# A change to a kernel

A Trainium2 kernel in Tile for eight cores. Each change is traced through the code before it is run; then its result is given, and at the end why.

## The inputs

From the reference program:

~~~python
D_MODEL = 1024
BATCH = 1
SEQ = 512
DEPTH = 1
HEAD_DIM = 64
N_META = 16
BLOCK_Q = 128
PAD = BLOCK_Q - N_META
SEG_BLOCKS = 8
SUB = 64
RWKV_HEADS = 6
SB_HEADS = 5
FOX_HEADS = 5
RWKV_W = RWKV_HEADS * HEAD_DIM
SB_W = SB_HEADS * HEAD_DIM
FOX_W = FOX_HEADS * HEAD_DIM
DECAY_RANK = 64
ICLR_RANK = 64
N_BRANCH = 3
SHIFT_W = 3 * RWKV_W + DECAY_RANK + ICLR_RANK
REST_W = 3 * SB_W + 3 * FOX_W + FOX_HEADS + N_BRANCH * D_MODEL
D_IN = SHIFT_W + REST_W
N_GROUPS = 4
EXPERTS_PER_GROUP = 4
N_EXPERTS = N_GROUPS * EXPERTS_PER_GROUP
TOP_K = 2
D_EXPERT = 256
NORM_EPS = 1e-6
RWKV_LN_EPS = 64e-5
NEG_INF = -1e30
kernel_name = "hybrid_rwkv7_stickbreak_fox_hiermoe"
~~~

## The kernel

This version passes the check below. Parts that the changes do not touch are left out, as marked.

~~~python
import numpy as np
import ml_dtypes
import concourse.bass as bass
from concourse import mybir
ALU = mybir.AluOpType
ACT = mybir.ActivationFunctionType
AXL = mybir.AxisListType
BF = mybir.dt.bfloat16
F16 = mybir.dt.float16
F32 = mybir.dt.float32
F32R = mybir.dt.float32r
MESH = ("core_a", "core_b", "hbm")
G8 = [list(range(8))]
EPS = 1e-6
LN_EPS = 64e-5
DBG = False
C_SLOT = 24
def input_shard_spec():
    return {}
def _consts():
    p = np.arange(128)[:, None]
    f = np.arange(128)[None, :]
    blocks = {}
    blocks["ident"] = (p == f)
    blocks["blk"] = (p // 64 == f // 64)
# ... lines 26 to 32 left out
    blocks["cum"] = np.concatenate([(p <= f), np.ones((128, 400))], axis=1)
# ... lines 34 to 36 left out
    off, cols, o = {}, [], 0
    for k, v in blocks.items():
        v = np.asarray(v, np.float32)
        off[k] = (o, o + v.shape[1])
        o += v.shape[1]
        cols.append(v)
    return np.concatenate(cols, axis=1).astype(ml_dtypes.bfloat16), off
def kernel(tc, ins, outs):
    nc = tc.nc
    V, S, PE, GP, SY = nc.vector, nc.scalar, nc.tensor, nc.gpsimd, nc.sync
# ... lines 47 to 50 left out
    pid = nc.partition_id()
    W = ins["w_in"]
    out = outs[0]
    cnp, coff = _consts()
    cdram = nc.inline_tensor(cnp, name="consts_bf")
    with tc.sbuf_pool(name="keep", bufs=1) as keep, tc.psum_pool(name="psum", bufs=1) as psum:
        def P1(shape, dt=F32, bufs=4):
            return psum.tile(shape, dt, name="p1", tag="p1", bufs=bufs)
        def table(i):
# ... lines 60 to 81 stand in the diff
        S.dma_start(out=xs[0][0:16, :], in_=ins["meta_tokens"][:, :])
        SY.dma_start(out=xs[0][16:128, :], in_=x2[0:112, :])
        S.dma_start(out=xs[1][:], in_=x2[112:240, :])
        SY.dma_start(out=xs[2][:], in_=x2[240:368, :])
        SY.dma_start(out=xs[3][:], in_=x2[368:496, :])
        SY.dma_start(out=xs[4][0:16, :], in_=x2[496:512, :])
        GP.dma_start(out=prow[8:16, :], in_=ins["norm2_g"][0].rearrange("(k p) -> k p", p=128))
        ident = C("ident")
        id32 = keep.tile([128, 128], F32, name="id32")
        blkr = keep.tile([128, 128], F32R, name="blkr")
        idh = keep.tile([128, 128], F16, name="idh")
# ... lines 93 to 99 stand in the diff
        GP.memset(epsb[:, 0:1], EPS)
# ... lines 101 to 111 stand in the diff
            S.activation(sq_junk[0:nt, :], xs[j][0:nt, :], ACT.Square, accum_out=ss[0:nt, j:j + 1])
            S.activation(rt[0:nt, j:j + 1], ss[0:nt, j:j + 1], ACT.Ln, bias=epsb[0:nt, 0:1], scale=1.0 / 1024)
            S.activation(rt[0:nt, j:j + 1], rt[0:nt, j:j + 1], ACT.Exp, scale=-0.5)
            V.tensor_scalar(dg[0:nt, j, 0, 0:nt], ident[0:nt, 0:nt], rt[0:nt, j:j + 1], None, op0=ALU.mult)
            V.scalar_tensor_tensor(dg[0:nt, j, 1, 0:nt], in0=ident[0:nt, 0:nt], scalar=rt[0:nt, j:j + 1], in1=dg[0:nt, j, 0, 0:nt], op0=ALU.mult, op1=ALU.subtract)
            if j == 0:
                ptp = P1([128, 16], BF)
                PE.transpose(ptp[:, 0:8], prow[0:8, :], ident[0:8, 0:8])
                V.tensor_copy(gcol[:, 0:8], ptp[:, 0:8])
            pt = P2([128, 8, 128])
            for k in range(8):
                for i in range(2):
                    PE.matmul(pt[:, k, 0:nt], lhsT=xs[j][0:nt, 128 * k:128 * k + 128], rhs=dg[0:nt, j, i, 0:nt], start=(i == 0), stop=(i == 1))
# ... lines 125 to 135 stand in the diff
                stg = pool.tile([128, 8, 128], BF, name="stg", tag="stg", bufs=3)
                SY.dma_start(out=stg[:], in_=W[0, :, bass.ds(pid * 128 + (3205 + 1024 * b), 128)].rearrange("(k p) c -> p k c", p=128))
                GP.tensor_copy(wgt[:, b], stg[:])
            SY.dma_start(out=xown[:], in_=x2[bass.ds(pid * 64, 64), :])
            SY.dma_start(out=wp[:, 0:3], in_=ins["w_p_rwkv"][0].rearrange("(r p) c -> p r c", p=128))
            SY.dma_start(out=wp[0:64, 3:8], in_=ins["w_p_sb"][0].rearrange("(r p) c -> p r c", p=64))
# ... lines 142 to 147 stand in the diff
        def ymine(rows, a, b):
            return pay[rows, a // 64:b // 64, 0:64]
        def tk(ap):
            return ap.rearrange("p (s f) -> p s f", f=64)
        def proj(wt):
            ps = P2([128, 2, 512])
            for h in range(2):
                for k in range(8):
                    PE.matmul(ps[:, h, 0:264], lhsT=wt[:, k, :], rhs=xT[:, k, 264 * h:264 * h + 264],
                              start=(k == 0), stop=(k == 7))
            return ps
        def gates():
            for b in range(3):
                ps = P1([128, 512])
# ... lines 162 to 174 stand in the diff
                cp(w_[:], stg[:])
            pr = T([128, 16], BF, "pr")
            wup = T([128, 128], BF, "wup")
            mu_ = ins["rwkv_mu"]
            hsl = bass.ds(rp * 128, 128)
            for i in range(3):
                GP.dma_start(out=pr[:, i:i + 1], in_=mu_[:, bass.ds(rp * 128 + 384 * i, 128)].rearrange("o p -> p o"))
            GP.dma_start(out=pr[:, 3:4], in_=mu_[:, 1152:1280].rearrange("o p -> p o"))
            GP.dma_start(out=wup[0:64, :], in_=ins["rwkv_w_up"][0][:, hsl])
            GP.dma_start(out=wup[64:128, :], in_=ins["rwkv_a_up"][0][:, hsl])
            rows = [ins[nm][:, hsl] for nm in ("rwkv_w0", "rwkv_a0")]
            rows += [ins[nm].rearrange("o h d -> o (h d)")[:, hsl] for nm in ("rwkv_k_k", "rwkv_k_a", "rwkv_r_k")]
# ... lines 187 to 193 left out
            pc = T([128, 11], F32, "pc")
            V.tensor_copy(pc[:], pr[:, 0:11])
            pd = T([128, 8], F32, "pd")
# ... lines 197 to 205 left out
            def shifted(nm, i, wt, dt=F32, width=576, lead=48):
                ps = proj(wt)
                tmp = pool.tile([128, 529], F32, name="tmp", tag="tmp", bufs=2)
                us = T([128, width], dt, "us_" + nm)
                GP.memset(tmp[:, 0:1], 0.0)
                GP.memset(us[:, 0:lead].bitcast(F32), 0.0)
                if width > lead + 528:
                    GP.memset(us[:, lead + 528:].bitcast(F32), 0.0)
                S.activation(half(tmp, 1), ps[:, :, 0:264], ACT.Copy, scale=pc[:, i:i + 1])
# ... lines 215 to 223 stand in the diff
            sq = pool.tile([128, 528], F32R, name="sq", tag="qa")
            S.activation(sq[:], uk[:, 48:576], ACT.Square, scale=pc[:, 6:7])
            psw = P2([128, 2, 512])
            for h in range(2):
                PE.matmul(psw[:, h, 0:264], lhsT=wup[0:64, :], rhs=wa2[0:64, 264 * h:264 * h + 264], start=True, stop=True)
            psa = P2([128, 2, 512])
# ... lines 230 to 232 left out
            sa = pool.tile([128, 576], F32, name="sa", tag="r2")
            GP.memset(ld[:, 0:48], 0.0)
            GP.memset(sa[:, 0:48], 0.0)
# ... lines 236 to 239 left out
            E = T([128, 9, 65], F32, "E")
# ... lines 241 to 252 left out
            S.activation(nrm[:], nrm[:], ACT.Exp, scale=-0.5)
            kk = pool.tile([128, 576], F32, name="kk", tag="r4")
            GP.memset(kk[:, 0:48], 0.0)
            V.scalar_tensor_tensor(kk[:, 48:576], in0=uk[:, 48:576], scalar=pc[:, 6:7], in1=nrm[:], op0=ALU.mult, op1=ALU.mult)
            dump("L", L[:]); dump("kk", kk[:]); dump("sa", sa[:])
            art = T([128, 9, 2, 64], F32R, "art")
            bkt = T([128, 9, 3, 64], F32R, "bkt")
            bkh = T([128, 9, 3, 64], F32R, "bkh")
            a16 = T([128, 9, 64], F16, "a16")
            V.scalar_tensor_tensor(art[:, :, 0, :], in0=c3(kk), scalar=-1.0, in1=E[:, :, 0:64], op0=ALU.mult, op1=ALU.mult)
            bv = pool.tile([128, 576], F32, name="bv", tag="qc")
            V.tensor_tensor(bv[:], in0=sa[:], in1=kk[:], op=ALU.mult)
# ... lines 265 to 284 stand in the diff
            BK = T([128, 9, 128], F32R, "BK")
            BKb = T([128, 9, 64], F16, "BKb")
            G5 = ((0, 5), (5, 9))
            groups = ((0, 3), (3, 6), (6, 9))
            GA = T([128, 9, 2, 64], F16, "GA")
# ... lines 290 to 305 stand in the diff
                for w in range(w0, w1):
                    PE.matmul(pv[:, w - w0, :], lhsT=uv[:, 64 * (w + 1):64 * (w + 1) + 128], rhs=idr[:], start=True, stop=True)
                a0, a1 = max(w0, 0), w1
                S.copy(UV[0:64, a0:a1, 64:128], pv[0:64, a0 - w0:a1 - w0, 64:128])
                b0, b1 = w0 + 1, min(w1 + 1, 9)
                S.copy(UV[64:128, b0:b1, 0:64], pv[64:128, b0 - 1 - w0:b1 - 1 - w0, 0:64])
# ... lines 312 to 328 stand in the diff
                for c in range(9):
                    for h in range(2):
                        PE.transpose(pa[H[h], c, :], a16[H[h], c, :], idh[H[h], H[h]])
                S.copy(X[:, :, 0:64], pa[:])
                for c0, c1 in G5:
                    n = c1 - c0
                    pz = P1([128, 5, 64])
                    for c in range(c0, c1):
# ... lines 337 to 359 stand in the diff
                    n = c1 - c0
                    Pn = pool.tile([128, 5, 64], F16, name="Pn", tag=f"Pn{g}", bufs=2)
                    pp_ = mm(n, Qc[g], Pc[g])
                    S.copy(Pn[:, 0:n], pp_)
                    if l < 5:
# ... lines 365 to 381 stand in the diff
                    c1 = min(c0 + 3, g1)
                    n = c1 - c0
                    pw = P1([128, 3, 128])
                    for c in range(c0, c1):
                        for h in range(2):
                            PE.matmul(pw[H[h], c - c0, :], lhsT=TTc[g][H[h], c - g0, :], rhs=X[H[h], c, :], start=True, stop=True)
                    S.copy(Wt[:, c0:c1, :], pw[:, 0:n, 0:64])
                    for h in range(2):
                        V.tensor_copy(UV[H[h], c0:c1, H[h]], pw[H[h], 0:n, 64:128])
# ... lines 391 to 394 left out
            for c0, c1 in G5:
                n = c1 - c0
                pm = P1([128, 5, 64])
                pq = P1([128, 5, 64])
                for c in range(c0, c1):
                    for h in range(2):
                        PE.matmul(pm[H[h], c - c0, :], lhsT=Wt[H[h], c, :], rhs=BKb[H[h], c, :], start=True, stop=True)
                        PE.matmul(pq[H[h], c - c0, :], lhsT=Wt[H[h], c, :], rhs=GRb[H[h], c, :], start=True, stop=True)
# ... lines 403 to 408 stand in the diff
                PE.matmul(pS[:], lhsT=BK[:, c, :], rhs=UV[:, c, :], start=True, stop=(c == 0))
                if c == 0:
                    S.copy(SS[:, 1, :], pS[:])
                else:
                    PE.matmul(pS[:], lhsT=MT[:, c, :], rhs=SS[:, c, :], start=False, stop=True)
                    V.scalar_tensor_tensor(SS[:, c + 1, :], in0=SS[:, c, :].bitcast(F32), scalar=E[:, c, 64:65], in1=pS[:], op0=ALU.mult, op1=ALU.add)
            Y = T([128, 512], F32R, "Y")
            Yf = Y[:].bitcast(F32)
            ysq = pool.tile([128, 512], F32R, name="ysq", tag="qa")
            mean = pool.tile([128, 512], F32, name="mean", tag="r1")
            msq = pool.tile([128, 512], F32, name="msq", tag="r3")
            var = pool.tile([128, 512], F32, name="var", tag="r2")
# ... lines 421 to 452 stand in the diff
            ap_ = nc.s_assert_within(pid, 3, 7, skip_runtime_bounds_check_because="this arm runs on cores 3 to 7 only")
# ... lines 454 to 460 stand in the diff
                cp(w_[:, :, 0:128], stg[:])
            stf = T([128, 8, 1], BF, "stf")
            SY.dma_start(out=stf[:], in_=W[0, :, bass.ds(ap_ + (3200 - 3), 1)].rearrange("(k p) c -> p k c", p=128))
            V.tensor_copy(wvv[:, :, 128:129], stf[:])
            pr = T([16, 128], BF, "pr")
            GP.memset(pr[:], 1.0)
            GP.dma_start(out=pr[0:1, 64:128], in_=ins["fox_q_g"][:, :])
            GP.dma_start(out=pr[1:2, 64:128], in_=ins["fox_k_g"][:, :])
            fbt = T([128, 1], BF, "fbt")
            GP.dma_start(out=fbt[:], in_=ins["fox_f_b"][0, bass.ds(ap_ - 3, 1)].partition_broadcast(128))
            load_late(pool)
            V.tensor_copy(blkr[:], C("blk"))
            pp = P1([128, 16], BF)
            PE.transpose(pp[:], pr[:], ident[0:16, 0:16])
            pc = T([128, 2], F32, "pc")
# ... lines 476 to 490 left out
            ps = proj(wkk)
# ... lines 492 to 579 left out
            def fox(t):
# ... lines 581 to 589 left out
                nm = pool.tile([128, 1], F32, name="nm", tag="nm", bufs=2)
# ... lines 591 to 622 left out
        for arm in tc.Switch(role, 2, arms):
            if arm == 0:
                with tc.sbuf_pool(name="arm_r", bufs=1) as pool:
                    rwkv_arm(pool)
            else:
                with tc.sbuf_pool(name="arm_a", bufs=1) as pool:
                    attn_arm(pool)
        dump("pay", pay[:])
        with tc.sbuf_pool(name="late", bufs=1) as late:
            def T(shape, dt, name):
                return late.tile(shape, dt, name=name)
            def alltoall(dst, src, pat):
                with tc.collective(replica_groups=G8, shared_outs=[dst], sems=1) as cc:
# ... lines 636 to 653 stand in the diff
                PE.transpose(px[:, k, :], xown[:, 128 * k:128 * k + 128], ident[0:64, 0:64])
            V.tensor_copy(xoT[:], px[:])
            pg2 = P1([128, 16], BF)
# ... lines 657 to 663 stand in the diff
            for b in range(3):
                S.activation(gt[:, b], mall[:, :, 64 + 64 * b:128 + 64 * b], ACT.Tanh, scale=0.5)
            tc.keep_in_program_order(table(6))
            pa = P1([128, 8, 64]); pbb = P1([128, 8, 64]); pcc = P1([128, 8, 64])
            for d in range(8):
                ds_ = slice(128 * d, 128 * d + 128)
                for r in range(3):
                    PE.matmul(pa[:, d, :], lhsT=wp[:, r, ds_], rhs=mall[:, r, 0:64], start=(r == 0), stop=(r == 2))
            for d in range(8):
                ds_ = slice(128 * d, 128 * d + 128)
                for r in range(3, 8):
                    PE.matmul(pbb[:, d, :], lhsT=wp[0:64, r, ds_], rhs=mall[0:64, r, 0:64], start=(r == 3), stop=(r == 7))
                    PE.matmul(pcc[:, d, :], lhsT=wp[64:128, r, ds_], rhs=mall[64:128, r, 0:64], start=(r == 3), stop=(r == 7))
            m1 = T([128, 8, 64], F32, "m1"); m2 = T([128, 8, 64], F32, "m2"); m3 = T([128, 8, 64], F32, "m3")
            mer = T([128, 8, 64], F16, "mer")
            V.scalar_tensor_tensor(m1[:], in0=gt[:, 0], scalar=1.0, in1=pa[:], op0=ALU.add, op1=ALU.mult)
            for q in (slice(0, 4), slice(4, 8)):
                V.scalar_tensor_tensor(m2[:, q], in0=gt[:, 1, q], scalar=1.0, in1=pbb[:, q], op0=ALU.add, op1=ALU.mult)
                V.scalar_tensor_tensor(m3[:, q], in0=gt[:, 2, q], scalar=1.0, in1=pcc[:, q], op0=ALU.add, op1=ALU.mult)
                GP.tensor_tensor(m1[:, q], in0=m1[:, q], in1=m2[:, q], op=ALU.add)
                V.tensor_tensor(mer[:, q], in0=m1[:, q], in1=m3[:, q], op=ALU.add)
            ph = P1([128, 8, 64])
            for d in range(8):
# ... lines 687 to 704 stand in the diff
            lg = T([64, 20], F32, "lg")
# ... lines 706 to 716 stand in the diff
            V.tensor_scalar(pen[:], lg[:, 0:4], ngm[:, 0:1], 0.0, op0=ALU.add, op1=ALU.is_lt)
            lem = T([64, 4, 4], F32, "lem")
            V.scalar_tensor_tensor(lem[:], in0=pen[:].unsqueeze(2).to_broadcast([64, 4, 4]), scalar=-1e30, in1=lg[:, 4:20].rearrange("p (g e) -> p g e", g=4), op0=ALU.mult, op1=ALU.add)
            lemf = lem[:].rearrange("p g e -> p (g e)")
            top = T([64, 8], F32, "top")
            V.max(top[:], lemf)
            is1 = T([64, 16], F32, "is1"); M = T([64, 16], BF, "M")
# ... lines 724 to 730 stand in the diff
            sel = T([64, 16, C_SLOT], F16, "sel")
            V.tensor_tensor(sel[:], in0=C("slot", slice(0, 64)).rearrange("p (e s) -> p e s", e=16), in1=posm[:].unsqueeze(2).to_broadcast([64, 16, C_SLOT]), op=ALU.is_equal)
            F2 = 2 * C_SLOT
            sd = T([128, 8, 8, F2], F16, "sd")
            for d in range(8):
                pd_ = P1([128, 8, F2])
                PE.matmul(pd_[:].rearrange("p a b -> p (a b)"), lhsT=tt[:, 128 * d:128 * d + 128], rhs=sel[:].rearrange("p e s -> p (e s)"), start=True, stop=True)
                (V.tensor_copy if d % 2 else S.copy)(sd[:, :, d, :], pd_[:])
            rd = T([128, 8, 8, F2], F16, "rd")
            alltoall(rd[:].rearrange("p r d f -> p r (d f)"), sd[:].rearrange("p r d f -> p r (d f)"), "R p S f -> S p R f")
            tc.keep_in_program_order(table(6))
# ... lines 742 to 752 left out
            cw = T([64, 16], F32, "cw")
            V.tensor_scalar(is1[:], lemf, top[:, 0:1], None, op0=ALU.is_equal)
            dw = T([64, 1], F32, "dw")
            V.tensor_tensor(dw[:], in0=w1[:], in1=w2[:], op=ALU.subtract)
            V.tensor_scalar(cw[:], M[:], w2[:, 0:1], None, op0=ALU.mult)
            V.scalar_tensor_tensor(cw[:], in0=is1[:], scalar=dw[:, 0:1], in1=cw[:], op0=ALU.mult, op1=ALU.add)
            dump("cw", cw[:])
            selw = T([64, 16, C_SLOT], F16, "selw")
            V.tensor_tensor(selw[:], in0=sel[:], in1=cw[:].unsqueeze(2).to_broadcast([64, 16, C_SLOT]), op=ALU.mult)
            KT = 4 * C_SLOT
            selT = T([KT, 4, 64], F16, "selT")
            pst = P1([KT, 4, 64], F16)
            for q in range(4):
# ... lines 766 to 782 stand in the diff
            yp = T([128, 8, 8, F2], BF, "yp")
            for d in range(8):
                py = P1([128, 2, 256])
                for e in range(2):
                    for i in range(2):
                        PE.matmul(py[:, e, 0:NT], lhsT=md[:, e, i, 128 * d:128 * d + 128], rhs=he[:, e, i, :], start=(i == 0), stop=(i == 1))
                (V.tensor_copy if d % 2 else S.copy)(
                    yp[:, :, d, :].rearrange("p s (e c) -> p e s c", e=2), py[:, :, 0:NT].rearrange("p e (s c) -> p e s c", s=8))
            yr = T([128, 8, 8, F2], BF, "yr")
            alltoall(yr[:], yp[:], "R p S d f -> S p d R f")
            ys = T([KT, 4, 1024], BF, "ys")
            of = T([64, 1024], BF, "of")
            for q in range(4):
                pk = P1([KT, 8, 128], BF)
# ... lines 797 to 812 stand in the diff
~~~

## The check

Each version is built for the chip and then run in the instruction-level simulator with its race detector on. The run must end, and the outputs must be finite and agree with the reference within bounds. A version can fail by a data race, a semaphore race, a deadlock, NaN or inf, wrong values, a read of memory that it has not written, or a refusal by the build. The simulator fills memory that was never written with NaN and refuses most reads of bytes that still belong to an earlier tile. Tile gives a tile its slot at its first write; tiles of one tag take their slots in the order in which the code first writes them, while other ready work may be reordered; a deadlock over slots is found when the kernel is built.

## Change 1, to the kernel above

~~~diff
--- before.py
+++ after.py
@@ -60,22 +60,26 @@
             ins_ = S.add_instruction(mybir.InstLoadActFuncSet(
                 act_func_set_id=i, name=nc.get_next_instruction_name(), engine=mybir.EngineType.Activation))
             return ins_
+        def warm(ps, n):
+            for _ in range(n):
+                PE.matmul(ps, lhsT=zer[:, 0:128], rhs=zer[:, 0:ps.free_size()], start=True, stop=True)
         def P2(shape, dt=F32):
             return psum.tile(shape, dt, name="p2", tag="p2", bufs=2)
         cb = keep.tile([128, cnp.shape[1]], BF, name="cb")
         def C(k, rows=slice(0, 128)):
             a, b = coff[k]
             return cb[rows, a:b]
+        zer = keep.tile([128, 512], BF, name="zer")
+        GP.memset(zer[:], 0.0)
+        warm(P1([128, 512])[:], 13)
         role = nc.snap((pid + 5) >> 3) if hasattr(nc, "snap") else (pid + 5) >> 3
         by_engine = {e: role for e in (mybir.EngineType.PE, mybir.EngineType.Activation, mybir.EngineType.DVE, mybir.EngineType.Pool, mybir.EngineType.SP)}
         arms = tc.switch_hint(by_engine, 2, "role")
         tc.keep_in_program_order(table(6))
         n_id = coff["gamask"][1]
-        xs = []
+        xall = keep.tile([128, 5, 1024], BF, name="xall")
+        xs = [xall[:, j] for j in range(5)]
         x2 = ins["x"][0]
-        for j in range(5):
-            t = keep.tile([128, 1024], BF, name=f"xs{j}")
-            xs.append(t)
         prow = keep.tile([16, 128], BF, name="prow")
         SY.dma_start(out=cb[:, 0:n_id], in_=cdram[:, 0:n_id])
         GP.dma_start(out=prow[0:8, :], in_=ins["norm1_g"][0].rearrange("(k p) -> k p", p=128))
@@ -93,7 +97,7 @@
         epsb = keep.tile([128, 2], F32, name="epsb")
         ss = keep.tile([128, 5], F32, name="ss")
         onesf = keep.tile([128, 2], F32, name="onesf")
-        onesb = keep.tile([64, 1], BF, name="onesb")
+        onesb = keep.tile([128, 1], BF, name="onesb")
         GP.memset(onesf[:], 1.0)
         GP.memset(onesb[:], 1.0)
         GP.memset(ss[:], 1.0)
@@ -101,11 +105,13 @@
         GP.memset(epsb[:, 1:2], LN_EPS)
         V.tensor_copy(idh[:], ident)
         GP.tensor_copy(id32[:], ident)
-        xT = keep.tile([128, 8, 640], F32R, name="xT")
+        xbig = keep.tile([128, 5120], F32R, name="xbig")
+        xT = xbig[:].rearrange("p (k t) -> p k t", k=8)
         GP.memset(xT[:, :, 528:640].bitcast(F32), 0.0)
         rt = keep.tile([128, 5], F32, name="rt")
         gcol = keep.tile([128, 16], F32, name="gcol")
-        sq_junk = keep.tile([128, 1024], BF, name="sq_junk")
+        wp = keep.tile([128, 8, 1024], BF, name="wp")
+        sq_junk = wp[:, 7, :]
         dg = keep.tile([128, 5, 2, 128], F16, name="dg")
         for j in range(5):
             nt = 128 if j < 4 else 16
@@ -125,11 +131,23 @@
             V.tensor_tensor(xT[:, :, 128 * j:128 * j + nt], in0=pt[:, :, 0:nt],
                             in1=gcol[:, 0:8].unsqueeze(2).to_broadcast([128, 8, nt]), op=ALU.mult)
         dump("xT", xT[:, :, 0:528].bitcast(F32))
-        wgt = keep.tile([128, 3, 8, 128], F32R, name="wgt")
-        wp = keep.tile([128, 8, 1024], BF, name="wp")
+        gbig = keep.tile([128, 3072], F32R, name="gbig")
+        wgt = gbig[:].rearrange("p (b k c) -> p b k c", b=3, k=8)
+        mg = xall[:].rearrange("p j c -> p (j c)")[:, 0:4096].rearrange("p (e k c) -> p e k c", e=2, k=8)
+        wout = xbig[:, 0:4096].bitcast(BF).rearrange("p (k c) -> p k c", k=8)
+        mu = [t_.bitcast(BF).rearrange("p (k c) -> p k c", k=8) for t_ in (xbig[:, 4096:5120], gbig[:, 2048:3072])]
+        md = gbig[:, 0:2048].bitcast(BF).rearrange("p (e k c) -> p e k c", e=2, k=2)
+        def load_moe():
+            SY.dma_start(out=wout, in_=ins["w_out"][0].rearrange("(k p) c -> p k c", p=128))
+            for e in range(2):
+                SY.dma_start(out=mg[:, e], in_=ins["moe_w_gate"][0, bass.ds(pid * 2 + e, 1)].rearrange("o (k p) c -> p (o k) c", p=128))
+                SY.dma_start(out=mu[e], in_=ins["moe_w_up"][0, bass.ds(pid * 2 + e, 1)].rearrange("o (k p) c -> p (o k) c", p=128))
+            for e in range(2):
+                SY.dma_start(out=md[:, e], in_=ins["moe_w_down"][0, bass.ds(pid * 2 + e, 1)].rearrange("o (k p) c -> p (o k) c", p=128))
         wr = keep.tile([128, 8, 20], BF, name="wr")
         rbias = keep.tile([64, 20], BF, name="rbias")
         xown = keep.tile([64, 1024], BF, name="xown")
+        g2row = keep.tile([64, 1024], BF, name="g2row")
         def load_late(pool):
             SY.dma_start(out=cb[:, n_id:], in_=cdram[:, n_id:])
             for b in range(3):
@@ -142,6 +160,7 @@
             SY.dma_start(out=wp[64:128, 3:8], in_=ins["w_p_fox"][0].rearrange("(r p) c -> p r c", p=64))
             SY.dma_start(out=wr[:, :, 0:4], in_=ins["moe_wg"][0].rearrange("(k p) c -> p k c", p=128))
             SY.dma_start(out=wr[:, :, 4:20], in_=ins["moe_we"][0].rearrange("(k p) c -> p k c", p=128))
+            SY.dma_start(out=g2row[:], in_=ins["norm2_g"][0].partition_broadcast(64))
             SY.dma_start(out=rbias[:, 0:4], in_=ins["moe_bg"][0].partition_broadcast(64))
             SY.dma_start(out=rbias[:, 4:20], in_=ins["moe_be"][0].partition_broadcast(64))
         pay = keep.tile([128, 8, 256], F16, name="pay")
@@ -162,13 +181,14 @@
                 for k in range(8):
                     PE.matmul(ps[:], lhsT=wgt[:, b, k, :], rhs=xT[:, k, 16:528], start=(k == 0), stop=(k == 7))
                 S.copy(pay[:, :, 64 + 64 * b:128 + 64 * b], tk(ps[:]))
+            load_moe()
         def rwkv_arm(pool):
             def T(shape, dt, name):
                 return pool.tile(shape, dt, name=name)
             rp = nc.s_assert_within(pid, 0, 2, skip_runtime_bounds_check_because="this arm runs on cores 0 to 2 only")
             wk = T([128, 8, 128], F32R, "wk"); wa = T([128, 8, 128], F32R, "wa")
             wrr = T([128, 8, 128], F32R, "wrr"); wv = T([128, 8, 128], F32R, "wv")
-            for w_, off, dyn, cp in ((wa, 1152, 0, V.tensor_copy), (wk, 384, 1, S.copy), (wrr, 0, 1, V.tensor_copy), (wv, 768, 1, S.copy)):
+            for w_, off, dyn, cp in ((wa, 1152, 0, S.copy), (wk, 384, 1, S.copy), (wrr, 0, 1, S.copy), (wv, 768, 1, S.copy)):
                 src = W[0, :, bass.ds(rp * 128 + off, 128)] if dyn else W[0, :, off:off + 128]
                 stg = pool.tile([128, 8, 128], BF, name="stg", tag="stg", bufs=3)
                 SY.dma_start(out=stg[:], in_=src.rearrange("(k p) c -> p k c", p=128))
@@ -215,9 +235,9 @@
                 V.scalar_tensor_tensor(half(us, lead), in0=ps[:, :, 0:264], scalar=pd[:, i:i + 1], in1=half(tmp), op0=ALU.mult, op1=ALU.add)
                 dump("us_" + nm, us[:].bitcast(F32))
                 return us
+            tc.keep_in_program_order(table(2))
             uw = shifted("wa", 3, wa)
             wa2 = T([128, 528], F16, "wa2")
-            tc.keep_in_program_order(table(2))
             S.activation(wa2[0:64, :], uw[0:64, 48:576], ACT.Tanh)
             V.tensor_copy(wa2[64:128, :], uw[64:128, 48:576])
             uk = shifted("k", 1, wk)
@@ -265,20 +285,16 @@
             V.tensor_tensor(bkt[:, :, 0, :], in0=c3(bv), in1=Gi[:], op=ALU.mult)
             S.copy(bkt[64:128, :, 2, :], bkt[64:128, :, 0, :].bitcast(F32))
             kp = T([128, 576], F32, "kp")
-            V.tensor_scalar(kp[:], sa[:], pc[:, 7:8], pd[:, 4:5], op0=ALU.mult, op1=ALU.add)
-            V.tensor_tensor(kp[:], in0=kp[:], in1=uk[:], op=ALU.mult)
+            GP.tensor_scalar(kp[:], sa[:], pc[:, 7:8], pd[:, 4:5], op0=ALU.mult, op1=ALU.add)
+            GP.tensor_tensor(kp[:], in0=kp[:], in1=uk[:], op=ALU.mult)
             V.tensor_tensor(bkt[:, :, 1, :], in0=c3(kp), in1=Gi[:], op=ALU.mult)
             ur = shifted("r", 0, wrr)
             GP.tensor_tensor(art[:, :, 1, :], in0=c3(ur), in1=E[:, :, 1:65], op=ALU.mult)
-            rk = T([128, 512], F32R, "rk")
-            rk0 = pool.tile([128, 512], F32, name="rk0", tag="qa")
-            GP.tensor_scalar(rk0[:], ur[:, 64:576], pc[:, 8:9], None, op0=ALU.mult)
-            GP.tensor_tensor(rk[:], in0=rk0[:], in1=kp[:, 64:576], op=ALU.mult)
             uv = shifted("v", 2, wv, F32R, 704, 112)
             gates()
             S.copy(a16[:], art[:, :, 0, :].bitcast(F32))
             for i in range(2):
-                V.tensor_tensor(bkh[:, :, i, :], in0=bkt[:, :, i, :].bitcast(F32), in1=E[:, :, 64:65].to_broadcast([128, 9, 64]), op=ALU.mult)
+                GP.tensor_tensor(bkh[:, :, i, :], in0=bkt[:, :, i, :].bitcast(F32), in1=E[:, :, 64:65].to_broadcast([128, 9, 64]), op=ALU.mult)
             S.copy(bkh[:, :, 2, :], bkh[:, :, 0, :].bitcast(F32))
             H = (slice(0, 64), slice(64, 128))
             UV = T([128, 9, 128], F32R, "UV")
@@ -290,16 +306,27 @@
             GR = T([128, 9, 2, 64], F32R, "GR")
             GRb = T([128, 9, 64], F16, "GRb")
             gm = C("gamask")
-            for c0, c1 in groups:
-                n = c1 - c0
-                for h in range(2):
-                    pg = P1([128, 3, 128])
-                    for c in range(c0, c1):
-                        PE.matmul(pg[:, c - c0, :], lhsT=bkt[H[h], c, h:h + 2, :].rearrange("p b t -> p (b t)"),
-                                  rhs=art[H[h], c].rearrange("p b t -> p (b t)"), start=True, stop=True)
-                    V.tensor_tensor(GA[:, c0:c1, h, :], in0=pg[:, :, 0:64], in1=gm[:, 0:64].unsqueeze(1).to_broadcast([128, n, 64]), op=ALU.mult)
-                    V.tensor_tensor(GR[:, c0:c1, h, :], in0=pg[:, :, 64:128], in1=gm[:, 64:128].unsqueeze(1).to_broadcast([128, n, 64]), op=ALU.mult)
-                    GP.tensor_copy(GRb[H[h], c0:c1], GR[H[h], c0:c1, h, :].bitcast(F32))
+            def gmat(out, c, h):
+                PE.matmul(out, lhsT=bkt[H[h], c, h:h + 2, :].rearrange("p b t -> p (b t)"),
+                          rhs=art[H[h], c].rearrange("p b t -> p (b t)"), start=True, stop=True)
+            gA = gm[:, 0:64].unsqueeze(1)
+            gR = gm[:, 64:128].unsqueeze(1)
+            pgs = []
+            for h in range(2):
+                pg = P2([128, 8, 128])
+                for c in range(8):
+                    gmat(pg[:, c, :], c, h)
+                pgs.append(pg)
+                V.tensor_tensor(GA[:, 0:8, h, :], in0=pg[:, :, 0:64], in1=gA.to_broadcast([128, 8, 64]), op=ALU.mult)
+            pg8 = P1([128, 2, 128])
+            for h in range(2):
+                gmat(pg8[:, h, :], 8, h)
+            V.tensor_tensor(GA[:, 8], in0=pg8[:, :, 0:64], in1=gA.to_broadcast([128, 2, 64]), op=ALU.mult)
+            for h in range(2):
+                V.tensor_tensor(GR[:, 0:8, h, :], in0=pgs[h][:, :, 64:128], in1=gR.to_broadcast([128, 8, 64]), op=ALU.mult)
+            V.tensor_tensor(GR[:, 8], in0=pg8[:, :, 64:128], in1=gR.to_broadcast([128, 2, 64]), op=ALU.mult)
+            for h in range(2):
+                GP.tensor_copy(GRb[H[h]], GR[H[h], :, h, :].bitcast(F32))
             VA = T([128, 9, 64], F16, "VA")
             for w0, w1 in ((-1, 3), (3, 7), (7, 9)):
                 pv = P1([128, 4, 128])
@@ -312,17 +339,14 @@
             for h in range(2):
                 GP.tensor_copy(VA[H[1 - h]], UV[H[1 - h], :, H[h]].bitcast(F32))
             P0 = T([128, 9, 64], F16, "P0")
-            Q0 = T([128, 9, 64], F16, "Q0")
             TT = T([128, 9, 64], F16, "TT")
-            for h in range(2):
-                GP.tensor_copy(Q0[H[h]], GA[H[h], :, h, 0:64])
             ppz = P1([128, 9, 64], F16)
             for c in range(9):
                 for h in range(2):
                     PE.transpose(ppz[H[h], c, :], GA[H[h], c, h, :], idh[H[h], H[h]])
             S.copy(P0[:], ppz[:])
             for h in range(2):
-                V.tensor_tensor(TT[H[h]], in0=GA[H[h], :, h, 0:64], in1=idh[H[h], H[h]].unsqueeze(1).to_broadcast([64, 9, 64]), op=ALU.add)
+                (GP if h else V).tensor_tensor(TT[H[h]], in0=GA[H[h], :, h, 0:64], in1=idh[H[h], H[h]].unsqueeze(1).to_broadcast([64, 9, 64]), op=ALU.add)
             X = T([128, 9, 128], F16, "X")
             def make_x():
                 pa = P1([128, 9, 64], F16)
@@ -337,23 +361,27 @@
                         for h in range(2):
                             PE.matmul(pz[H[h], c - c0, :], lhsT=GA[H[1 - h], c, h, :], rhs=VA[H[1 - h], c, :], start=True, stop=True)
                     S.copy(X[:, c0:c1, 64:128], pz[:, 0:n])
-            def make_bk():
-                for c0, c1 in ((0, 4), (4, 8), (8, 9)):
+            def make_bk(c0, c1):
+                if True:
                     pv = P1([128, 4, 128])
                     for c in range(c0, c1):
                         for h in range(2):
                             PE.matmul(pv[:, c - c0, H[h]], lhsT=bkh[:, c, h:h + 2, :].rearrange("p b t -> p (b t)"), rhs=idr[:, H[h]], start=True, stop=True)
                     S.copy(BK[:, c0:c1, :], pv[:, 0:c1 - c0, :])
                 for h in range(2):
-                    GP.tensor_copy(BKb[H[h]], BK[H[h], :, H[h]].bitcast(F32))
-            Pc = [P0[:, c0:c1] for c0, c1 in G5]
-            Qc = [Q0[:, c0:c1] for c0, c1 in G5]
+                    GP.tensor_copy(BKb[H[h], c0:c1], BK[H[h], c0:c1, H[h]].bitcast(F32))
+            def at(ap):
+                return lambda h, c: ap[H[h], c, :]
+            Pc = [at(P0[:, c0:c1]) for c0, c1 in G5]
+            Qc = [None, None]
             TTc = [TT[:, c0:c1] for c0, c1 in G5]
-            def mm(n, L_, R_):
+            Qc = [(lambda h, c, c0=c0: GA[H[h], c0 + c, h, :]) for c0, c1 in G5]
+            def mm(n, L_, R_, fill=0):
                 ps = P1([128, 5, 64])
+                warm(ps[:].rearrange("p a b -> p (a b)"), fill)
                 for c in range(n):
                     for h in range(2):
-                        PE.matmul(ps[H[h], c, :], lhsT=L_[H[h], c, :], rhs=R_[H[h], c, :], start=True, stop=True)
+                        PE.matmul(ps[H[h], c, :], lhsT=L_(h, c), rhs=R_(h, c), start=True, stop=True)
                 return ps[:, 0:n]
             for l in range(1, 6):
                 for g, (c0, c1) in enumerate(G5):
@@ -365,17 +393,17 @@
                         Qn = pool.tile([128, 5, 64], F16, name="Qn", tag=f"Qn{g}", bufs=2)
                         pq = mm(n, Pc[g], Qc[g])
                         (V.tensor_copy if g else S.copy)(Qn[:, 0:n], pq)
-                        Qc[g] = Qn[:, 0:n]
-                    Pc[g] = Pn[:, 0:n]
+                        Qc[g] = at(Qn[:, 0:n])
+                    Pc[g] = at(Pn[:, 0:n])
                 for g, (c0, c1) in enumerate(G5):
                     n = c1 - c0
                     TTn = pool.tile([128, 5, 64], F16, name="TTn", tag=f"TTn{g}", bufs=2)
-                    V.tensor_tensor(TTn[:, 0:n], in0=mm(n, Pc[g], TTc[g]), in1=TTc[g], op=ALU.add)
+                    V.tensor_tensor(TTn[:, 0:n], in0=mm(n, Pc[g], at(TTc[g]), 1), in1=TTc[g], op=ALU.add)
                     TTc[g] = TTn[:, 0:n]
                 if l == 1:
                     make_x()
-                if l == 2:
-                    make_bk()
+                elif l < 5:
+                    make_bk(3 * l - 6, 3 * l - 3)
             Wt = T([128, 9, 64], F16, "Wt")
             for g, (g0, g1) in enumerate(G5):
                 for c0 in range(g0, g1, 3):
@@ -403,6 +431,10 @@
                 for h in range(2):
                     S.copy(MT[H[h], c0:c1, H[h]], pm[H[h], 0:n])
                     V.tensor_tensor(QT[H[h], c0:c1, H[h]], in0=pq[H[h], 0:n], in1=art[H[h], c0:c1, 1, :].bitcast(F32), op=ALU.add)
+            rk = T([128, 512], F32R, "rk")
+            rk0 = pool.tile([128, 512], F32, name="rk0", tag="qa")
+            GP.tensor_scalar(rk0[:], ur[:, 64:576], pc[:, 8:9], None, op0=ALU.mult)
+            GP.tensor_tensor(rk[:], in0=rk0[:], in1=kp[:, 64:576], op=ALU.mult)
             SS = T([128, 9, 128], F32R, "SS")
             def scan(c):
                 pS = P1([128, 128])
@@ -421,32 +453,41 @@
             bo = pool.tile([128, 512], F32, name="bo", tag="r4")
             def finish_y(c0, c1):
                 u = slice(64 * (c0 - 1), 64 * (c1 - 1))
-                py = P1([128, 4, 128])
+                py = P1([128, 4, 128])[:, 0:c1 - c0]
                 for c in range(c0, c1):
                     PE.matmul(py[:, c - c0, :], lhsT=SS[:, c, :], rhs=QT[:, c, :], start=True, stop=False)
                     PE.matmul(py[:, c - c0, :].rearrange("p (h t) -> p h t", h=2), lhsT=UV[:, c, :], rhs=GR[:, c], start=False, stop=True)
                 for h in range(2):
                     S.copy(tk(Y[H[h], u]), py[H[h], :, H[h]])
+                yield
                 S.activation(ysq[:, u], Yf[:, u], ACT.Square)
-                pmu = P1([128, 2, 256])
+                pmu = P1([128, 2, 256])[:, :, 0:u.stop - u.start]
                 PE.matmul(pmu[:, 0], lhsT=blkr[:], rhs=Y[:, u], start=True, stop=True)
                 PE.matmul(pmu[:, 1], lhsT=blkr[:], rhs=rk[:, u], start=True, stop=True)
-                pe2 = P1([128, 256])
-                PE.matmul(pe2[:], lhsT=blkr[:], rhs=ysq[:, u], start=True, stop=True)
+                pe2 = P1([128, 256])[:, 0:u.stop - u.start]
+                PE.matmul(pe2, lhsT=blkr[:], rhs=ysq[:, u], start=True, stop=True)
                 S.activation(msq[:, u], pmu[:, 0], ACT.Square, scale=1.0 / 64)
                 V.scalar_tensor_tensor(mean[:, u], in0=pmu[:, 0], scalar=-1.0 / 64, in1=Yf[:, u], op0=ALU.mult, op1=ALU.add)
-                V.scalar_tensor_tensor(var[:, u], in0=pe2[:], scalar=1.0 / 64, in1=msq[:, u], op0=ALU.mult, op1=ALU.subtract)
+                V.scalar_tensor_tensor(var[:, u], in0=pe2, scalar=1.0 / 64, in1=msq[:, u], op0=ALU.mult, op1=ALU.subtract)
+                yield
                 S.activation(var[:, u], var[:, u], ACT.Ln, bias=epsb[:, 1:2])
                 S.activation(var[:, u], var[:, u], ACT.Exp, scale=-0.5)
+                yield
                 V.tensor_tensor(bo[:, u], in0=pmu[:, 1], in1=uv[:, 64 * c0 + 64:64 * c1 + 64].bitcast(F32), op=ALU.mult)
                 V.scalar_tensor_tensor(mean[:, u], in0=mean[:, u], scalar=pc[:, 9:10], in1=var[:, u], op0=ALU.mult, op1=ALU.mult)
                 V.scalar_tensor_tensor(ymine(slice(0, 128), u.start, u.stop), in0=tk(mean[:, u]), scalar=pc[:, 10:11], in1=tk(bo[:, u]), op0=ALU.add, op1=ALU.add)
             for c in range(5):
                 scan(c)
-            finish_y(1, 5)
+            first = finish_y(1, 5)
             for c in range(5, 8):
+                next(first)
                 scan(c)
-            finish_y(5, 9)
+            second = finish_y(5, 8)
+            next(first, None)
+            third = finish_y(8, 9)
+            for _ in range(4):
+                next(second, None)
+                next(third, None)
         def attn_arm(pool):
             def T(shape, dt, name):
                 return pool.tile(shape, dt, name=name)
@@ -454,7 +495,7 @@
             wq = T([128, 8, 128], F32R, "wq"); wkk = T([128, 8, 128], F32R, "wkk"); wvv = T([128, 8, 130], F32R, "wvv")
             GP.memset(wvv[:, :, 129:130].bitcast(F32), 0.0)
             base = ap_ * 64 - 192
-            for w_, o_, cp in ((wkk, 320, V.tensor_copy), (wq, 0, S.copy), (wvv, 640, V.tensor_copy)):
+            for w_, o_, cp in ((wkk, 320, S.copy), (wq, 0, S.copy), (wvv, 640, S.copy)):
                 stg = pool.tile([128, 8, 128], BF, name="stg", tag="stg", bufs=3)
                 SY.dma_start(out=stg[:, :, 0:64], in_=W[0, :, bass.ds(base + (1280 + o_), 64)].rearrange("(k p) c -> p k c", p=128))
                 SY.dma_start(out=stg[:, :, 64:128], in_=W[0, :, bass.ds(base + (2240 + o_), 64)].rearrange("(k p) c -> p k c", p=128))
@@ -636,18 +677,8 @@
                     (recv,) = cc.sems
                     inc = cc.remote_dma_broadcast_einops(dst, src, remote_sem=recv, rearrange=pat)
                     cc.wait_inc(recv, inc, acquire=[dst])
-            wout = T([128, 8, 1024], BF, "wout")
-            mg = late.tile([128, 2, 8, 256], BF, name="mg")
-            mu = late.tile([128, 2, 8, 256], BF, name="mu")
-            md = late.tile([128, 2, 2, 1024], BF, name="md")
             mall = T([128, 8, 256], F16, "mall")
             alltoall(mall[:], pay[:], "R p S f -> S p R f")
-            SY.dma_start(out=wout[:], in_=ins["w_out"][0].rearrange("(k p) c -> p k c", p=128))
-            for e in range(2):
-                SY.dma_start(out=mg[:, e], in_=ins["moe_w_gate"][0, bass.ds(pid * 2 + e, 1)].rearrange("o (k p) c -> p (o k) c", p=128))
-                SY.dma_start(out=mu[:, e], in_=ins["moe_w_up"][0, bass.ds(pid * 2 + e, 1)].rearrange("o (k p) c -> p (o k) c", p=128))
-            for e in range(2):
-                SY.dma_start(out=md[:, e], in_=ins["moe_w_down"][0, bass.ds(pid * 2 + e, 1)].rearrange("o (k p) c -> p (o k) c", p=128))
             xoT = T([128, 8, 64], F32, "xoT")
             px = P1([128, 8, 64], BF)
             for k in range(8):
@@ -657,7 +688,10 @@
             PE.transpose(pg2[:], prow[:], ident[0:16, 0:16])
             V.tensor_copy(gcol[:, 8:16], pg2[:, 8:16])
             wr32 = T([128, 8, 20], F32, "wr32")
-            V.tensor_copy(wr32[:], wr[:])
+            V.tensor_tensor(wr32[:], in0=wr[:], in1=gcol[:, 8:16].unsqueeze(2).to_broadcast([128, 8, 20]), op=ALU.mult)
+            wrs = T([128, 2, 8, 20], F16, "wrs")
+            V.tensor_copy(wrs[:, 0], wr32[:])
+            V.tensor_tensor(wrs[:, 1], in0=wr32[:], in1=wrs[:, 0], op=ALU.subtract)
             gt = T([128, 3, 8, 64], F32, "gt")
             S.copy(gt[:, 0, 0, 0:1], epsb[:, 0:1])
             tc.keep_in_program_order(table(18))
@@ -687,18 +721,23 @@
                 for r in range(8):
                     PE.matmul(ph[:, d, :], lhsT=wout[:, r, 128 * d:128 * d + 128], rhs=mer[:, r, :], start=(r == 0), stop=(r == 7))
             hT = T([128, 8, 64], F32, "hT")
-            hg = T([128, 8, 64], F32, "hg")
-            hsq = T([128, 8, 64], F32, "hsq")
+            hh_ = T([128, 2, 8, 64], F16, "hh_")
+            hsq = T([128, 8, 64], BF, "hsq")
             for q in (slice(0, 4), slice(4, 8)):
                 V.scalar_tensor_tensor(hT[:, q], in0=ph[:, q], scalar=0.5, in1=xoT[:, q], op0=ALU.mult, op1=ALU.add)
                 S.activation(hsq[:, q], hT[:, q], ACT.Square)
-                V.tensor_tensor(hg[:, q], in0=hT[:, q], in1=gcol[:, 8 + q.start:8 + q.stop].unsqueeze(2).to_broadcast([128, 4, 64]), op=ALU.mult)
+                V.tensor_copy(hh_[:, 0, q], hT[:, q])
+                V.tensor_tensor(hh_[:, 1, q], in0=hT[:, q], in1=hh_[:, 0, q], op=ALU.subtract)
             dump("hT", hT[:])
             pl_ = P1([64, 32])
+            ptt_ = P1([64, 8, 128], F16)
             for d in range(8):
-                PE.matmul(pl_[:, 20:21], lhsT=hsq[:, d, :], rhs=onesf[:, 0:1], start=(d == 0), stop=(d == 7))
+                PE.transpose(ptt_[:, d, :], hh_[:, 0, d, :], idh[:])
             for d in range(8):
-                PE.matmul(pl_[:, 0:20], lhsT=hg[:, d, :], rhs=wr32[:, d, :], start=(d == 0), stop=(d == 7))
+                PE.matmul(pl_[:, 20:21], lhsT=hsq[:, d, :], rhs=onesb[:], start=(d == 0), stop=(d == 7))
+            for i, j in ((0, 0), (1, 0), (0, 1)):
+                for d in range(8):
+                    PE.matmul(pl_[:, 0:20], lhsT=hh_[:, i, d, :], rhs=wrs[:, j, d, :], start=(i + j + d == 0), stop=(j == 1 and d == 7))
             rn = T([64, 1], F32, "rn")
             S.activation(rn[:], pl_[:, 20:21], ACT.Ln, scale=1.0 / 1024, bias=epsb[0:64, 0:1])
             S.activation(rn[:], rn[:], ACT.Exp, scale=-0.5)
@@ -706,11 +745,6 @@
             V.scalar_tensor_tensor(lg[:], in0=pl_[:, 0:20], scalar=rn[:, 0:1], in1=rbias[:], op0=ALU.mult, op1=ALU.add)
             dump("lg", lg[:])
             tt = T([64, 1024], F16, "tt")
-            for q in range(2):
-                ptt_ = P1([64, 4, 128])
-                for d in range(4):
-                    PE.transpose(ptt_[:, d, :], hg[:, 4 * q + d, :], id32[:])
-                S.activation(tt[:, 512 * q:512 * q + 512].rearrange("p (a b) -> p a b", a=4), ptt_[:], ACT.Copy, scale=rn[:, 0:1])
             ngm = T([64, 1], F32, "ngm")
             V.tensor_reduce(ngm[:], lg[:, 0:4], axis=AXL.X, op=ALU.max, negate=True)
             pen = T([64, 4], F32, "pen")
@@ -724,7 +758,8 @@
             V.tensor_scalar(M[:], lemf, top[:, 1:2], None, op0=ALU.is_ge)
             ppos = P1([64, 32])
             PE.matmul(ppos[:, 0:16], lhsT=C("sbmask", slice(0, 64))[:, 0:64], rhs=M[:], start=True, stop=True)
-            PE.matmul(ppos[0:1, 16:32], lhsT=onesb[:], rhs=M[:], start=True, stop=True)
+            PE.matmul(ppos[0:1, 16:32], lhsT=onesb[0:64], rhs=M[:], start=True, stop=True)
+            V.scalar_tensor_tensor(tt[:].rearrange("p (a b) -> p a b", a=8), in0=ptt_[:], scalar=rn[:, 0:1], in1=g2row[:].rearrange("p (a b) -> p a b", a=8), op0=ALU.mult, op1=ALU.mult)
             posm = T([64, 16], F32, "posm")
             V.scalar_tensor_tensor(posm[:], in0=M[:], scalar=-128.0, in1=ppos[:, 0:16], op0=ALU.mult, op1=ALU.add)
             NS = 16 * C_SLOT
@@ -766,17 +801,18 @@
                 PE.transpose(pst[:, q, :], selw[:, 4 * q:4 * q + 4, :].rearrange("p e s -> p (e s)"), idh[0:64, 0:64])
             V.tensor_copy(selT[:], pst[:])
             po = P2([64, 2, 512])
-            for d in range(8):
-                PE.matmul(po[:, d // 4, 128 * (d % 4):128 * (d % 4) + 128], lhsT=hT[:, d, :], rhs=id32[:], start=(d % 4 == 0), stop=False)
+            for i in range(2):
+                for d in range(8):
+                    PE.matmul(po[:, d // 4, 128 * (d % 4):128 * (d % 4) + 128], lhsT=hh_[:, i, d, :], rhs=idh[:], start=(i == 0 and d % 4 == 0), stop=False)
             NT = 8 * C_SLOT
             he = T([128, 2, 2, NT], BF, "he")
             for e in range(2):
                 es = slice(C_SLOT * e, C_SLOT * e + C_SLOT)
                 pg = P1([128, 2, 256]); pu = P1([128, 2, 256])
-                for ww, pp_ in ((mg, pg), (mu, pu)):
+                for ww, pp_ in ((mg[:, e], pg), (mu[e], pu)):
                     for j in range(2):
                         for d in range(8):
-                            PE.matmul(pp_[:, j, 0:NT], lhsT=ww[:, e, d, 128 * j:128 * j + 128], rhs=rd[:, :, d, es], start=(d == 0), stop=(d == 7))
+                            PE.matmul(pp_[:, j, 0:NT], lhsT=ww[:, d, 128 * j:128 * j + 128], rhs=rd[:, :, d, es], start=(d == 0), stop=(d == 7))
                 sg_ = late.tile([128, 2, NT], F32, name="sg_", tag="sg_", bufs=2)
                 S.activation(sg_[:], pg[:, :, 0:NT], ACT.Silu)
                 V.tensor_tensor(he[:, e], in0=pu[:, :, 0:NT], in1=sg_[:], op=ALU.mult)
@@ -797,16 +833,16 @@
                 for d in range(8):
                     PE.transpose(pk[:, d, :], yr[:, d, 2 * q:2 * q + 2, :].rearrange("p r f -> p (r f)"), ident)
                 (V.tensor_copy if q % 2 else S.copy)(ys[:, q, :], pk[:].rearrange("p a b -> p (a b)"))
+            fin = T([64, 2, 8, 512], BF, "fin")
             for hh in range(2):
                 for q in range(4):
                     PE.matmul(po[:, hh, :], lhsT=selT[:, q, :], rhs=ys[:, q, 512 * hh:512 * hh + 512], start=False, stop=(q == 3))
+                (V.tensor_copy if hh else S.copy)(of[:, 512 * hh:512 * hh + 512], po[:, hh, :])
             for hh in range(2):
-                (V.tensor_copy if hh else S.copy)(of[:, 512 * hh:512 * hh + 512], po[:, hh, :])
-            fin = T([64, 8, 1024], BF, "fin")
-            with tc.collective(replica_groups=G8, shared_outs=[fin[:]], sems=1) as cc:
-                (recv,) = cc.sems
-                inc = cc.remote_dma_broadcast_einops(fin[:], of[:], remote_sem=recv, repeat="R p f -> S p R f")
-                cc.wait_inc(recv, inc, acquire=[fin[:]])
+                with tc.collective(replica_groups=G8, shared_outs=[fin[:, hh]], sems=1) as cc:
+                    (recv,) = cc.sems
+                    inc = cc.remote_dma_broadcast_einops(fin[:, hh], of[:, 512 * hh:512 * hh + 512], remote_sem=recv, repeat="R p f -> S p R f")
+                    cc.wait_inc(recv, inc, acquire=[fin[:, hh]])
             for hh in range(2):
                 eng = SY if hh == 0 else S
-                eng.dma_start(out=out[0].rearrange("(r p) d -> p r d", p=64)[:, 4 * hh:4 * hh + 4, :], in_=fin[:, 4 * hh:4 * hh + 4, :])
+                eng.dma_start(out=out[0].rearrange("(r p) d -> p r d", p=64)[:, :, 512 * hh:512 * hh + 512], in_=fin[:, hh])
~~~

### Trace

1. The diff, hunk by hunk.
 - `warm`/`zer`: a [128,512] BF zero tile, and 13 matmuls into one P1 bank.
 - `xall` replaces five xs tiles.
 - `onesb` grows to 128 rows. `xT` becomes a view of `xbig`, and `sq_junk` a view of `wp[:, 7, :]`.
 - `gbig` holds `wgt`; `mg`, `wout`, `mu`, `md` become views of `xall`, `xbig`, `gbig`, filled by `load_moe` at the end of `gates`. `g2row` is new.
 - Casts move to `S.copy`; `table(2)` moves earlier; `kp` and `bkh` go to GP; `rk` moves later.
 - G matrices: two P2 tiles plus one P1 tile `pg8`.
 - Q0 is dropped, `mm` takes functions and a fill, and `make_bk` is called three times.
 - `finish_y` becomes a generator run for (1,5), (5,8), (8,9).
 - Late part: f16 split `hh_`/`wrs`, `ptt_`, `tt`, and `po` from two halves.
 - The last collective is split in two.

2. Warm matmuls. `GP.memset(zer[:], 0.0)` precedes `warm(P1([128, 512])[:], 13)`. The operands are lhsT [128,128] and rhs [128,512], with 512 fp32 output columns, which is one bank. In `mm`, the fill is 320 columns, and the real matmuls then start with `start=True` on their own outputs. The zero product is finite and is overwritten wherever it is read. Nothing is left open.

3. Overlays, in bytes. `xbig` has 5120 words. `wout` takes words 0..4095 = 8192 bf16 = 8*1024, and `mu[0]` takes 1024 words = 2048 bf16 = 8*256. `gbig` has 3072 words: `md` takes 2048 = 4096 bf16 = 2*2*1024, and `mu[1]` takes the last 1024. `mg` takes 4096 of the 5120 bf16 of `xall`. No two overlap.
 Does `load_moe` overwrite xT before its last read? In `rwkv_arm` the last `proj` is in `shifted("v", ...)`, then `gates()` reads xT and wgt, and only then calls `load_moe()`. The same tiles carry the write-after-read edges. In `attn_arm` the call to `gates` is in left-out lines, so its order there is not visible.

4. `sq_junk` in `wp`. The Squares write `wp[0:nt, 7, :]`, and `load_late` then writes `wp[0:64, 3:8]` and `wp[64:128, 3:8]`. Row 7 is fully rewritten before `wp[0:64, r, ds_]` is read at r = 7. This closes.

5. GP work. `kp`, `bkh` and the second half of `TT` use only SBUF operands, so the GpSimd ban on PSUM is respected. `rk0` shares tag "qa" with `sq` and `ysq`. The printed order of first writes is sq, rk0, ysq, and rk0's only reader is the `rk` multiply just after it. No wait cycle arises. `ur` and `kp` are single tiles that are still live.

6. G matrices, the P2 part. For h = 0, `gmat(pg[:, c, :], c, 0)` runs c = 0..7 with 128 columns each: c = 0..3 in the first bank, c = 4..7 in the second. Operands are `bkt[0:64, ...]` and `art[0:64, c]`, so K = 64 on array rows 0-63, and all 128 output partitions are written. For h = 1 a second P2 tile receives rows 64-127. Two P2 slots of two banks each hold both, so the two row tiles write different banks.

7. G matrices, chunk 8. `pg8 = P1([128, 2, 128])` is 2*128*4 = 1024 bytes, so both halves lie in one bank.
 The loop issues `gmat(pg8[:, 0, :], 8, 0)` and then `gmat(pg8[:, 1, :], 8, 1)`. The first has lhsT `bkt[0:64, 8, 0:2, :]`, a row tile at 0. The second has lhsT `bkt[64:128, 8, 1:3, :]`, a row tile at 64. Both write partitions 0..127, hence all four quadrants of that same bank, in columns 0..127 and 128..255.
 Question: does something keep the two apart? They are adjacent on PE, neither reads what the other writes, and no other engine's result is awaited between them. Tile gives two TensorE instructions in one bank queue order only, which does not cover different row tiles.
 The Trainium skill's page on PSUM says different row tiles may not access the same bank at one time and that software must synchronize them; two such writes into one bank × quadrant raise the collision error. Its TensorE page says matmuls of different row groups overlap, starting about 4 ns apart. At 128 columns each runs about 53 ns warm, so they overlap. Disjoint columns do not help, since the collision goes by bank × quadrant.

8. Is step 7 contradicted by similar pairs? The removed loop made a fresh `pg = P1([128, 3, 128])` for every h, one bank per row tile. `pa`, `pz`, `pw`, `pm`, `ppz` and `mm` write `[H[h], ...]`, where a different row half goes with a different output half, so the quadrants differ. `pbb` and `pcc` use separate tiles. `make_bk` and the `pv` of VA contract over 128 rows. So `pg8` alone puts two row tiles of one tiling mode on the same quadrants of one bank. The finding stands.

9. Neumann loop. `Qc` binds `c0=c0`, so g = 1, c = 3 reads `GA[H[h], 8, h, :]`, written by the `GA[:, 8]` multiply. `make_bk(3*l-6, 3*l-3)` gives (0,3), (3,6), (6,9) for l = 2, 3, 4. All nine chunks are covered before the BKb reads.

10. Scan and `finish_y`. The P1 order is py, pS5, pmu, pe2, pS6, pS7. Only pmu stays live across yields, and with four slots pS6 and pS7 can take those of py and pS5. Afterwards come py, py, pmu, pe2, pmu, pe2; the last two can take the slots of the evacuated py tiles. `second` has u = 256:448 (192 columns) and needs SS 5..7; `third` has u = 448:512 and needs SS[8] from `scan(7)`. Four `next` calls finish both. No deadlock.

11. Late part. `pl_[:, 0:20]` starts only at i+j+d = 0 and stops at j = 1, d = 7; the column-20 group ends earlier, so the bit clear is harmless. `ptt_` is 8*128*2 = 2048 bytes, one bank. `tt` reads one PSUM input, with `g2row` in SBUF. In `po`, d = 0 and d = 4 at i = 0 clear the two banks, and the remaining first writes find clear bits. The f16 high and low halves rebuild hT closely.

12. Final collectives. Each hh has its own `recv` and its own half `fin[:, hh]`, with `of` written half by half first; the output DMA slices match [64,8,512]. Nothing printed crosses the two semaphores.

13. Weighing. The one fault found is `pg8`: two unordered TensorE row tiles on one bank and the same quadrants, adjacent in the queue on cores 0 to 2. It does not hang on slot timing. The remaining doubt is whether the two f32r matmuls are in fact treated as concurrent. The forecast is a PSUM bank conflict, reported as a data race.

Verdict before the run: it fails with a data race (chance of passing: 21 in 100).

### Result

The version failed with a data race.

~~~text
concourse.bass_interp.WorkerRaceCondition: Worker process crashed during simulation: 1 (exit code 1), 2 (exit code 1), 3 (exit code 1)
Worker 1 raised bass_rust.PsumBankConflict: PSUM bank conflict (core 0): PE WRITE(p1_621) and the earlier PE WRITE(p1_621) both use PSUM bank 3, partitions 0-31, and nothing orders them: the earlier instruction is PE instruction #303 and engine PE is only synchronized with PE instructions through #286. PSUM collision: two Tensor Engine matmuls from different row tiles (stationary operands at SBUF partitions 0 and 64, tiling mode 64x128) write the same PSUM bank quadrant (partitions 0-127 and 0-127) without ordering. The PE array runs different row tiles of one tiling mode concurrently; on trn2 [cut]
Prior Instruction I-622 :  PE Matmult out=[dt.float32@p1_621_set:[[256, 128], [1, 128]]] in=[dt.float32r@art_493_set+1024:[[1152, 64], [1, 128]], dt.float32r@bkt_494_set+1536:[[1728, 64], [1, 128]]] start_tensor_calc=True stop_tensor_calc=True tile_size=(64, 128) tile_position=(0, 0)  layer=timed_kernel
Current Instruction I-623 :  PE Matmult out=[dt.float32@p1_621_set+128:[[256, 128], [1, 128]]] in=[dt.float32r@art_493_set+74752:[[1152, 64], [1, 128]], dt.float32r@bkt_494_set+112192:[[1728, 64], [1, 128]]] start_tensor_calc=True stop_tensor_calc=True tile_size=(64, 128) tile_position=(64, 0)  update:S[PE_88]+=2 layer=timed_kernel
Prior Instruction Traceback:
File "kernel.py", line 667, in kernel
rwkv_arm(pool)
File "kernel.py", line 323, in rwkv_arm
gmat(pg8[:, h, :], 8, h)
File "kernel.py", line 310, in gmat
PE.matmul(out, lhsT=bkt[H[h], c, h:h + 2, :].rearrange("p b t -> p (b t)"),
~~~

## Trying a fix

Step 7 found this fault. I-622 and I-623 are its two `gmat` calls on `pg8`, here `p1_621` in bank 3: tile positions (0, 0) and (64, 0), outputs at columns 0 and 128, both on partitions 0-127. PE is synchronized only through #286, before #303. The message is cut after "on trn2".

~~~diff
--- before.py
+++ after.py
@@ -319,11 +319,13 @@
                 pgs.append(pg)
                 V.tensor_tensor(GA[:, 0:8, h, :], in0=pg[:, :, 0:64], in1=gA.to_broadcast([128, 8, 64]), op=ALU.mult)
-            pg8 = P1([128, 2, 128])
-            for h in range(2):
-                gmat(pg8[:, h, :], 8, h)
-            V.tensor_tensor(GA[:, 8], in0=pg8[:, :, 0:64], in1=gA.to_broadcast([128, 2, 64]), op=ALU.mult)
+            pg8 = [P1([128, 128]) for _ in range(2)]
+            for h in range(2):
+                gmat(pg8[h][:], 8, h)
+            for h in range(2):
+                V.tensor_tensor(GA[:, 8, h, :], in0=pg8[h][:, 0:64], in1=gm[:, 0:64], op=ALU.mult)
             for h in range(2):
                 V.tensor_tensor(GR[:, 0:8, h, :], in0=pgs[h][:, :, 64:128], in1=gR.to_broadcast([128, 8, 64]), op=ALU.mult)
-            V.tensor_tensor(GR[:, 8], in0=pg8[:, :, 64:128], in1=gR.to_broadcast([128, 2, 64]), op=ALU.mult)
+            for h in range(2):
+                V.tensor_tensor(GR[:, 8, h, :], in0=pg8[h][:, 64:128], in1=gm[:, 64:128], op=ALU.mult)
             for h in range(2):
                 GP.tensor_copy(GRb[H[h]], GR[H[h], :, h, :].bitcast(F32))
~~~

Each row tile of chunk 8 now writes its own live P1 tile, hence its own bank, and the masks and results stay the same. Two of the four P1 slots are held until the `GR` multiplies, which precede the `pv` tiles in the code, so no slot cycle forms. The other printed row pairs of one tiling mode use separate banks or quadrants. What remains is a fault hidden until now, most likely around the overlays, the left-out attention lines or the split collectives. Chance of passing: 82 in 100.

The patched version was refused by the build.

~~~text
[INTERNAL_ERROR] [NCC_INLA001] Unhandled exception with message: === BIR verification failed ===
Reason: Instruction output is consumed by FP32r matmult I-413 but is not rounded to FP32r
Instruction: I-584
Opcode: DMACopy
Instruction Source: (DMACopy: I-584)Source Kernel "test_kernel:timed_kernel"File "kernel.py",line 141
~~~

### A second try, on top of the first

The message names no bank conflict; it shows a second fault, which the first try did not touch. Counting from the hunk header that puts the `xT` multiply at line 131, line 141 is `SY.dma_start(out=wout, ...)` in `load_moe`, hence DMACopy I-584. `wout` is a bf16 view of words 0 to 4095 of `xbig`, an F32R tile whose view `xT` feeds the float32r matmuls of `proj` and `gates`; I-413 is likely one of them. The copy comes after those reads, but the verifier evidently pairs writer and reader on the storage, not by order. The overlay lines set it off. `mu[0]` in `xbig`, and `mu[1]` and `md` in `gbig` under `wgt`, carry the same slip. A repair can give these weights storage no float32r matmul reads. `late` held them before the change; room in `keep` beside the arms is unproven. `mg` in bf16 `xall` stays.

~~~diff
--- before.py
+++ after.py
@@ -135,14 +135,7 @@
         wgt = gbig[:].rearrange("p (b k c) -> p b k c", b=3, k=8)
         mg = xall[:].rearrange("p j c -> p (j c)")[:, 0:4096].rearrange("p (e k c) -> p e k c", e=2, k=8)
-        wout = xbig[:, 0:4096].bitcast(BF).rearrange("p (k c) -> p k c", k=8)
-        mu = [t_.bitcast(BF).rearrange("p (k c) -> p k c", k=8) for t_ in (xbig[:, 4096:5120], gbig[:, 2048:3072])]
-        md = gbig[:, 0:2048].bitcast(BF).rearrange("p (e k c) -> p e k c", e=2, k=2)
         def load_moe():
-            SY.dma_start(out=wout, in_=ins["w_out"][0].rearrange("(k p) c -> p k c", p=128))
             for e in range(2):
                 SY.dma_start(out=mg[:, e], in_=ins["moe_w_gate"][0, bass.ds(pid * 2 + e, 1)].rearrange("o (k p) c -> p (o k) c", p=128))
-                SY.dma_start(out=mu[e], in_=ins["moe_w_up"][0, bass.ds(pid * 2 + e, 1)].rearrange("o (k p) c -> p (o k) c", p=128))
-            for e in range(2):
-                SY.dma_start(out=md[:, e], in_=ins["moe_w_down"][0, bass.ds(pid * 2 + e, 1)].rearrange("o (k p) c -> p (o k) c", p=128))
         wr = keep.tile([128, 8, 20], BF, name="wr")
         rbias = keep.tile([64, 20], BF, name="rbias")
@@ -680,6 +673,14 @@
                     inc = cc.remote_dma_broadcast_einops(dst, src, remote_sem=recv, rearrange=pat)
                     cc.wait_inc(recv, inc, acquire=[dst])
+            wout = T([128, 8, 1024], BF, "wout")
+            mu = T([128, 2, 8, 256], BF, "mu")
+            md = T([128, 2, 2, 1024], BF, "md")
             mall = T([128, 8, 256], F16, "mall")
             alltoall(mall[:], pay[:], "R p S f -> S p R f")
+            SY.dma_start(out=wout[:], in_=ins["w_out"][0].rearrange("(k p) c -> p k c", p=128))
+            for e in range(2):
+                SY.dma_start(out=mu[:, e], in_=ins["moe_w_up"][0, bass.ds(pid * 2 + e, 1)].rearrange("o (k p) c -> p (o k) c", p=128))
+            for e in range(2):
+                SY.dma_start(out=md[:, e], in_=ins["moe_w_down"][0, bass.ds(pid * 2 + e, 1)].rearrange("o (k p) c -> p (o k) c", p=128))
             xoT = T([128, 8, 64], F32, "xoT")
             px = P1([128, 8, 64], BF)
@@ -812,5 +813,5 @@
                 es = slice(C_SLOT * e, C_SLOT * e + C_SLOT)
                 pg = P1([128, 2, 256]); pu = P1([128, 2, 256])
-                for ww, pp_ in ((mg[:, e], pg), (mu[e], pu)):
+                for ww, pp_ in ((mg[:, e], pg), (mu[:, e], pu)):
                     for j in range(2):
                         for d in range(8):
~~~

No printed DMA now writes `xbig` or `gbig`, so the refused pairing is gone for all three weights. `late` regains 32 KiB per partition but still holds 8 KiB less of weights than in the passing kernel, and `keep` changes by little. The loads stand where they stood there. `mg` still loads early over bf16 data only. The remaining risk is another build rule or a numeric fault not yet reported, which is moderate. Chance of passing: 83 in 100.

The patched version passed the check.

The last run confirms that the version builds and passes with both patches; it was not run on a chip. The patches cure both faults. Given up are the early loads of `wout`, `mu` and `md` and their overlays; `mg` keeps both. The move of these three was tested only together. That I-413 is a matmul of `proj` or `gates` stays a guess, and it is not known whether `keep` had room. The second try's words that the verifier pairs writer and reader on the storage are also only inferred: the runs show a refusal for a DMA through a view of a float32r tile, and do not show whether it goes by the tile or by the bytes. The printed code shows no other place to mend.

## Why change 1 failed

Two rules decide the case. The first is on the Trainium skill's PSUM page: different row tiles may not write one bank × quadrant at once, and disjoint columns do not help. The removed loop was protected by `pg = P1([128, 3, 128])` inside `for h`, a separate tile per row tile.

The second comes from the build's message: here, what a DMA from a kernel input writes and, as the message puts it, an FP32r matmul consumes must be rounded to FP32r. The runs bear out that a bf16 DMA through a view of a tile that such a matmul reads is refused, though in the code it follows the reads in `gates`. Before the change `wout`, `mu` and `md` were bf16 tiles of `late`, apart from `xT` and `wgt`.

A chip would be harmed by the first fault: the PSUM page reports error 1004 for this pairing at four or more fp32 columns per matmul; here there are 128. The second stops the build, so the runs show nothing of its effect on a chip. This kernel on a chip: not run.

The trace in hindsight. The forecast was right for the fault that the first run reported, and by the real cause, found in step 7. Step 13's doubt, whether the two f32r matmuls count as concurrent, is settled for the checker: it treats them so.

Step 13's "The one fault found is `pg8`" was true of the trace, but the version held a second fault. Step 3 checked the overlays for size, overlap among the new views and order against the last reads. Its "No two overlap" is true of the views it lists. It did not ask which dtype the shared storage is read in, and that is where the build refused the version after the first try. The order in `attn_arm` that step 3 left open rests on left-out lines.

The first run stopped at the conflict and so did not execute the code of steps 10 to 12. The patched version passed with their printed lines as the change wrote them, except that the loop of step 11's part over `mg` and `mu` now indexes `mu[:, e]`.

To carry over. When matmuls of one tiling mode whose operands start at different SBUF partitions (here 0 and 64) are gathered into one PSUM tile, check that outputs sharing a bank lie in different quadrants, or that something beyond queue order keeps the matmuls apart in time; disjoint columns and queue order are not enough. When a buffer is laid over a float32r tile, check the dtype of what writes it as well as sizes and order: here the build refused a bf16 DMA through a view of a tile that float32r matmuls read.
